# A change to a kernel

A Trainium2 kernel in Tile. Each change is traced through the code before it is run; then its result is given, and at the end why.

## The inputs

From the reference program:

~~~python
D_MODEL = 1024
BATCH = 1
SEQ = 256
DEPTH = 1
HEAD_DIM = 64
ROT_DIM = HEAD_DIM // 4
ROPE_THETA = 500000.0
QBLK = 128
DA_HEADS = 4
DA_V_DIM = 2 * HEAD_DIM
DA_QK_W = DA_HEADS * 2 * HEAD_DIM
DA_V_W = DA_HEADS * DA_V_DIM
DIL_PAIRS = ((128, 1), (512, 4), (2048, 16))
DIL_GROUPS = len(DIL_PAIRS)
DIL_HEADS = 8
DIL_W = DIL_HEADS * HEAD_DIM
IN_COLS = 2 * DA_QK_W + DA_V_W + 3 * DIL_GROUPS * DIL_W + 2 * D_MODEL
N_EXPERTS = 32
TOP_K = 4
D_FF = D_MODEL
SWIGLU_ALPHA = 1.702
SWIGLU_LIMIT = 7.0
MOE_BLK = 128
DN_ALPHA = (2 * DEPTH) ** 0.25
DN_BETA = (8 * DEPTH) ** -0.25
EPS = 1e-5
kernel_name = "hybrid_diffattn_dilated_moe_deepnorm"
_drawn_inputs = setup_inputs
def setup_inputs(seed: int = 0) -> dict:
    key = jax.random.key(seed)
    ks = jax.random.split(key, 24)
    f32 = jnp.float32
    L = DEPTH
    def nrm(k, shape, scale):
        return jax.random.normal(k, shape, f32) * scale
    return {
        "x": nrm(ks[0], (BATCH, SEQ, D_MODEL), 1.0),
        "w_in": nrm(ks[1], (L, D_MODEL, IN_COLS), D_MODEL ** -0.5),
        "b_gate": nrm(ks[2], (L, 2 * D_MODEL), 0.02),
        "lam_q1": nrm(ks[3], (L, HEAD_DIM), 0.1),
        "lam_k1": nrm(ks[4], (L, HEAD_DIM), 0.1),
        "lam_q2": nrm(ks[5], (L, HEAD_DIM), 0.1),
        "lam_k2": nrm(ks[6], (L, HEAD_DIM), 0.1),
        "subln_g": 1.0 + nrm(ks[7], (L, DA_V_DIM), 0.02),
        "w_oa": nrm(ks[8], (L, DA_V_W, D_MODEL), DA_V_W ** -0.5),
        "w_ob": nrm(ks[9], (L, DIL_W, D_MODEL), DIL_W ** -0.5),
        "w_o": nrm(ks[10], (L, D_MODEL, D_MODEL), DN_BETA * D_MODEL ** -0.5),
        "ln1_g": 1.0 + nrm(ks[11], (L, D_MODEL), 0.02),
        "ln1_b": nrm(ks[12], (L, D_MODEL), 0.02),
        "w_router": nrm(ks[13], (L, D_MODEL, N_EXPERTS), D_MODEL ** -0.5),
        "b_router": nrm(ks[14], (L, N_EXPERTS), 0.01),
        "w_gu": nrm(ks[15], (L, N_EXPERTS, D_MODEL, 2 * D_FF), D_MODEL ** -0.5),
        "b_gu": nrm(ks[16], (L, N_EXPERTS, 2 * D_FF), 0.02),
        "w_down": nrm(ks[17], (L, N_EXPERTS, D_FF, D_MODEL), DN_BETA * D_FF ** -0.5),
        "b_down": nrm(ks[18], (L, N_EXPERTS, D_MODEL), 0.02),
        "ln2_g": 1.0 + nrm(ks[19], (L, D_MODEL), 0.02),
        "ln2_b": nrm(ks[20], (L, D_MODEL), 0.02),
    }
def setup_inputs(seed=0):
    import zlib
    import numpy as np
    out = dict(_drawn_inputs(seed))
    spreads = {}
    factors = {'b_gate': 7.744,
     'lam_q1': 4.492,
     'lam_k1': 3.65,
     'lam_q2': 8.0,
     'subln_g': 5.358,
     'b_router': 4.492,
     'b_gu': 8.0,
     'b_down': 6.44,
     'ln2_g': 2.835,
     'ln2_b': 2.949}
    for name, (base, spread) in spreads.items():
        noise = np.random.default_rng([zlib.crc32(name.encode()), seed]).standard_normal(out[name].shape)
        drawn = base * np.exp(spread * noise) if base else spread * noise
        out[name] = __import__('jax').numpy.asarray(drawn.astype(out[name].dtype))
    for name, factor in factors.items():
        out[name] = (out[name] * factor).astype(out[name].dtype)
    return out
~~~

## The kernel

This version passes the check below. Parts that the changes do not touch are left out, as marked.

~~~python
from contextlib import ExitStack
import concourse.bass as bass
import concourse.tile as tile
from concourse import mybir
from concourse._compat import with_exitstack
F32 = mybir.dt.float32
F32R = mybir.dt.float32r
BF = mybir.dt.bfloat16
I32 = mybir.dt.int32
U32 = mybir.dt.uint32
AF = mybir.ActivationFunctionType
OP = mybir.AluOpType
AX = mybir.AxisListType
PSUM = bass.MemoryType.PSUM
T = 256
D = 1024
NE = 32
ALPHA = 2.0 ** 0.25
EPS = 1e-5
LAMBDA_INIT = 0.2
NEG = -1e30
TWO = {6: 2, 12: 3, 18: 4, 24: 5}
SCHED = [(0, 1), (1, 1)]
for _i in range(2, NE):
    SCHED.append((TWO[_i], 2) if _i in TWO else (_i + 4 - sum(p < _i for p in TWO), 1))
NST = 2
LATE = 20
AHEAD, PITCH = 3, 11
PARTS = (1, 4, 7, 8, 9, 11, 12)
FILLS = [(5, 6, 1), (7, 6, 1), (11, 7, 2), (12, 3, 2), (13, 2, 2), (13, 6, 1), (15, 3, 1), (18, 2, 2), (18, 5, 2)]
DIL = [(9, 5, "s00"), (9, 7, "s01"), (10, 0, "n00"), (10, 1, "s10"), (10, 2, "n01"), (10, 3, "s11"), (10, 4, "t0"),
       (10, 5, "n10", "u0"), (10, 6, "s20"), (10, 7, "n11"), (11, 0, "t1"), (11, 1, "u1", "s21"), (11, 2, "n20"),
       (11, 3, "s30"), (11, 4, "n21"), (11, 5, "s31"), (11, 6, "n30"), (11, 7, "n31"), (12, 2, "o0"), (12, 3, "t2"),
       (12, 4, "u2", "o1"), (12, 5, "t3"), (12, 6, "u3", "o2"), (12, 7, "o3")]
ORDER = [list(range(8)) + [8, 10, 9, 11], list(range(12))]
C_ID, C_IO = 0, 128
C_KEY, C_POS, C_CAP, C_IOE, C_FOLD = 256, 288, 320, 352, 384
C_KEYC, C_ECOL, C_NH = 416, 417, 418
NCONST = 419
C_TRI, C_CC, C_SS = 0, 128, 160
NFIRST = 192
@with_exitstack
def layer(ctx: ExitStack, tc: tile.TileContext, x_tok, x_t, wmix, b_gate, lam, subln, ln, lnc, w_r, b_r, *rest):
    nc = tc.nc
    EW, (b_down, consts, first, masks, out) = rest[:12], rest[12:]
    def bcast(ap):
        return bass.AP(tensor=ap.tensor, offset=ap.offset, ap=[[0, 128]] + [list(a) for a in ap.ap])
    cp = ctx.enter_context(tc.tile_pool(name="cp", bufs=1, side="left"))
    ringa = ctx.enter_context(tc.tile_pool(name="ringa", bufs=6, side="left"))
    xp = ctx.enter_context(tc.tile_pool(name="xp", bufs=1, side="right"))
    gp = ctx.enter_context(tc.tile_pool(name="gp", bufs=1, side="right"))
    xt = ringa.tile([128, 8, T], F32, tag="slot", name="xt")
    chunk0 = [ringa.tile([128, 2064], F32, tag="slot", name="w") for _ in range(2)]
    for k0, k1 in ((0, 1), (1, 2), (2, 4), (4, 6), (6, 8)):
        nc.sync.dma_start(xt[:, k0:k1], x_t[:, k0:k1])
        nc.sync.dma_start(chunk0[k0 // 4][:, k0 % 4 * 512:(k0 % 4 + k1 - k0) * 512], wmix[0, :, k0 * 512:k1 * 512])
    x1 = xp.tile([128, 2, D], F32)
    def wchunk(i):
        if i == 0:
            return chunk0
        w = [ringa.tile([128, 2064], F32, tag="slot", name="w") for _ in range(2)]
        for h in range(2):
            nc.sync.dma_start(w[h][:, 0:2048], wmix[i, :, h * 2048:h * 2048 + 2048])
        return w
    wch = {0: wchunk(0), 1: wchunk(1)}
    cst = cp.tile([128, NCONST], F32)
    nc.sync.dma_start(cst, consts)
    ident = cst[:, C_ID:C_ID + 128]
    mhalf = cst[:, C_NH:C_NH + 1]
    lrow = cp.tile([32, 128], F32)
    nc.sync.dma_start(lrow, ln)
    tri = cp.tile([128, 128], BF)
    ones = cp.tile([128, 128], BF)
    man = ctx.enter_context(tc.manual_schedule())
    nc.vector.memset(ones, 1.0)
    mix = ExitStack()
    att = ExitStack()
    mp = mix.enter_context(tc.tile_pool(name="mp", bufs=1, side="right"))
    ws = mix.enter_context(tc.tile_pool(name="ws", bufs=4, side="right"))
    att2 = ExitStack()
    early = ctx.enter_context(tc.tile_pool(name="ringe", bufs=2, side="left"))
    ap = att.enter_context(tc.tile_pool(name="ap", bufs=1, side="left"))
    sc = att2.enter_context(tc.tile_pool(name="sc", bufs=2, side="right"))
    ps1s = ExitStack()
    ps1 = ps1s.enter_context(tc.tile_pool(name="ps1", bufs=1, space=PSUM))
    cs1 = ap.tile([128, NFIRST], F32)
    nc.sync.dma_start(cs1, first)
    msk = ap.tile([128, 896], F32)
    nc.sync.dma_start(msk, masks)
    lamt = ap.tile([128, 4, 64], F32, name="lamt")
    slg = ap.tile([128, 128], F32, name="slg")
    nc.sync.dma_start(lamt.rearrange("p a d -> p (a d)"), bcast(lam))
    nc.sync.dma_start(slg, bcast(subln))
    def small(shape, name):
        return ws.tile(shape, F32, name=name, bufs=1)
    wr = small([128, 8, NE], "wr")
    brow = small([128, NE], "brow")
    csr = small([128, NE], "csr")
    wrg = small([128, 8, NE], "wrg")
    lg = small([128, 2, NE], "lg")
    lts = small([128, 128], "lts")
    eq = small([128, 2, 4, NE], "eq")
    bc = mp.tile([128, D], F32, tag="bc", name="bgate")
    def slots8(names, n):
        return [mp.tile([128, 2064], F32R, tag=f"a{i}", name=x)[:, 0:2048].rearrange("p (k t) -> p k t", k=n)
                for i, x in enumerate(names)]
    xh, xl = slots8(("xh", "xl"), 8)
    def split(h, l, src):
        nc.scalar.copy(h, src)
        nc.vector.tensor_tensor(l, src, h.bitcast(F32), op=OP.subtract)
    warm = ps1.tile([128, 128], F32, tag="s", name="warm", bufs=2)
    for i in range(31):
        nc.tensor.matmul(warm, ones, ones, start=i == 0, stop=i == 30)
    lsum = cp.tile([128, 4], F32)
    waiting = []
    def step(f):
        f()
        for d in waiting:
            d[0] -= 1
        due = [d for d in waiting if d[0] <= 0]
        waiting[:] = [d for d in waiting if d[0] > 0]
        for d in due:
            d[1]()
    def later(delay, f):
        waiting.append([delay, f])
    def drain():
        while waiting:
            waiting.pop(0)[1]()
    CH = [0, 1, 2, 3, 4, 6, 7, 9, 10, 5, 8, 11, 12, 16, 13, 14, 15, 17, 18, 19]
    SEQ = []
    for i in CH:
        SEQ += [(i, k, 0) for k in range(8)] if i < 16 else [(i, k, c) for c in range(2) for k in range(4)]
    parts, made = {}, [0]
    def fresh():
        h = ws.tile([128, 512], F32R, tag="wh", name="wh")
        l = ws.tile([128, 512], F32R, tag="wl", name="wl")
        return h, l
    def ahead(n):
        while made[0] < min(n, len(SEQ)):
            i, k, c = SEQ[made[0]]
            made[0] += 1
            if i == 0:
                split(xh[:, k], xl[:, k], xt[:, k])
            if (i, c) == (19, 0):
                if k % 2 == 0:
                    w3.append(gp.tile([128, 2, 2, 512], F32R, tag=f"g{2 + k // 2}", name="w3"))
                hl = w3[-1][:, k % 2, 0], w3[-1][:, k % 2, 1]
            else:
                hl = fresh()
            if i < 16:
                src = wch[i][k // 4][:, k % 4 * 512:k % 4 * 512 + 512]
            else:
                src = wch[i][c][:, k * 512:k * 512 + 512]
            split(*hl, src)
            parts[i, k, c] = hl
    w3 = []
    def tile_of(x, t):
        return x[..., t * 128:t * 128 + 128]
    def turn_of(x, t):
        return x[:, t:T:2]
    def classes(x):
        return x.rearrange("p (t c i) -> p c i t", t=2, c=4)
    def three(o, ah, al, hl, k, t, first, last, of=tile_of):
        h, l = of(ah[:, k], t), of(al[:, k], t)
        n = 0
        for o in o if isinstance(o, tuple) else (o,):
            cs = slice(n, n + o.shape[1])
            n = cs.stop
            nc.tensor.matmul(o, h, hl[0][:, cs], start=first, stop=False)
            nc.tensor.matmul(o, h, hl[1][:, cs], start=False, stop=False)
            nc.tensor.matmul(o, l, hl[0][:, cs], start=False, stop=last)
    def run(i, k, c, acc, ah, al, ka, first, last, of=tile_of):
        p = CH.index(i)
        s_ = SEQ.index((i, k, c)) % 8
        if s_ == (1 if p else 5) and p + 2 < len(CH):
            wch[CH[p + 2]] = wchunk(CH[p + 2])
        ahead(8 * p + s_ + 1 + AHEAD)
        def f():
            for t in range(2):
                three(acc[t], ah, al, parts[i, k, c], ka, t, first, last, of)
        step(f)
        for hook in hooks.get((p, s_), ()):
            hook()
    hooks = {}
    def at(p, s_, f):
        hooks.setdefault((p, s_), []).append(f)
    def proj(i, of=turn_of):
        acc = [ps1.tile([128, 512], F32, tag="acc", name="acc", bufs=4) for _ in range(2)]
        for k in range(8):
            run(i, k, 0, acc, xh, xl, k, k == 0, k == 7, of)
        return acc
    def proj_qk(i):
        acc = proj(i)
        stage[0] += 1
        q = qs[:, stage[0] % 2]
        for t in range(2):
            nc.scalar.copy(q[:, t], acc[t])
        qv = q.rearrange("p t (h e) -> p t h e", e=64)
        qT = ap.tile([128, 4, T], F32, tag="qkT", name="qT", bufs=6)
        def flip(t):
            p = ps1.tile([128, 4, 128], F32, tag="tp", name="tp", bufs=2)
            for c in range(4):
                nc.tensor.transpose(p[:, c], q[:, t, c * 128:c * 128 + 128], ident)
            nc.vector.tensor_copy(qT[:, :, t * 128:t * 128 + 128], p)
        for t in range(2):
            ra = ap.tile([128, 8, 16], F32, tag="ra", name="ra", bufs=2)
            rb = ap.tile([128, 8, 16], F32, tag="rb", name="rb", bufs=2)
            cc = cs1[:, C_CC + 16 * t:C_CC + 16 * t + 16][:, None, :].to_broadcast([128, 8, 16])
            s0 = cs1[:, C_SS + 16 * t:C_SS + 16 * t + 8][:, None, :].to_broadcast([128, 8, 8])
            s1 = cs1[:, C_SS + 16 * t + 8:C_SS + 16 * t + 16][:, None, :].to_broadcast([128, 8, 8])
            nc.gpsimd.tensor_tensor(ra, qv[:, t, :, 0:16], cc, op=OP.mult)
            nc.gpsimd.tensor_tensor(rb[:, :, 0:8], qv[:, t, :, 8:16], s0, op=OP.mult)
            nc.gpsimd.tensor_tensor(rb[:, :, 8:16], qv[:, t, :, 0:8], s1, op=OP.mult)
            nc.gpsimd.tensor_tensor(qv[:, t, :, 0:16], ra, rb, op=OP.add)
            later(3 + 2 * t, lambda t=t: flip(t))
        return qT
    def proj_v(i):
        acc = proj(i)
        v = vs[:, i > 2]
        for t in range(2):
            nc.scalar.copy(v[:, t], acc[t])
        return v
    def proj_vc(i, g):
        acc = proj(i, tile_of)
        for t in range(2):
            for u in range(2):
                def out(t=t, u=u):
                    nc.scalar.copy(vc[g * 64:g * 64 + 64, 2 * t + u], acc[t][u * 64:u * 64 + 64])
                later(1 + t, out) if t else out()
    def y_tile(i):
        return gp.tile([128, 2, 4, T], F32R, tag=f"g{i}", name=f"y{i}")
    ya, yb = y_tile(0), []
    qs = gp.tile([128, 2, 2, 512], F32, tag="g1", name="qs")
    vs = gp.tile([128, 2, 2, 512], F32, tag="g2", name="vs")
    stage = [0]
    vc = gp.tile([128, 4, 512], F32, tag="g3", name="vc")
    gates = []
    neglam = lsum[:, 3:4]
    def lambdas():
        scr = ap.tile([128, 64], F32, tag="ya", name="scr", bufs=2)
        for j in range(2):
            nc.vector.tensor_tensor_reduce(scr, lamt[:, 2 * j], lamt[:, 2 * j + 1], scale=1.0, scalar=0.0,
                                           op0=OP.mult, op1=OP.add, accum_out=lsum[:, j:j + 1])
        nc.scalar.activation(lsum[:, 0:2], lsum[:, 0:2], AF.Exp)
        nc.vector.tensor_scalar(lsum[:, 2:3], lsum[:, 0:1], lsum[:, 1:2], LAMBDA_INIT, op0=OP.subtract, op1=OP.add)
        nc.vector.tensor_scalar(neglam, lsum[:, 2:3], -1.0, None, op0=OP.mult)
        nc.vector.tensor_scalar(slg, slg, 1.0 - LAMBDA_INIT, None, op0=OP.mult)
        nc.vector.tensor_copy(tri, cs1[:, C_TRI:C_TRI + 128])
    def head(h):
        e = sc.tile([128, 2, 384], F32, tag="e", name="e", bufs=2)
        st = sc.tile([128, 16], F32, tag="st", name="st")
        of, MASK = (slice(0, 128), slice(128, 384)), (msk[:, 256:384], msk[:, 0:256])
        def scores(c):
            s = ps1.tile([128, 384], F32, tag="s", name="s", bufs=2)
            rs = slice(c * 64, c * 64 + 64)
            for t in range(2):
                nc.tensor.matmul(s[:, of[t]], tile_of(qa[rs, h], t), ka[rs, h, 0:128 + 128 * t], start=True, stop=True)
            for t in range(2):
                i = 2 * c + t
                nc.vector.tensor_tensor_reduce(e[:, c, of[t]], s[:, of[t]], MASK[t], scale=1.0, scalar=-3e38,
                                               op0=OP.add, op1=OP.max, accum_out=st[:, i:i + 1])
            nc.vector.tensor_scalar(st[:, 4 + 2 * c:6 + 2 * c], st[:, 2 * c:2 * c + 2], -0.125, None, op0=OP.mult)
            for t in range(2):
                i = 2 * c + t
                nc.scalar.activation(e[:, c, of[t]], e[:, c, of[t]], AF.Exp, bias=st[:, 4 + i:5 + i], scale=0.125,
                                     accum_out=st[:, 8 + i:9 + i])
        def difference():
            nc.vector.reciprocal(st[:, 12:16], st[:, 8:12])
            nc.vector.tensor_scalar(st[:, 14:16], st[:, 14:16], neglam, None, op0=OP.mult)
            for t in range(2):
                nc.vector.tensor_scalar(e[:, 1, of[t]], e[:, 1, of[t]], st[:, 14 + t:15 + t], None, op0=OP.mult)
                nc.vector.scalar_tensor_tensor(e[:, 0, of[t]], e[:, 0, of[t]], st[:, 12 + t:13 + t], e[:, 1, of[t]],
                                               op0=OP.mult, op1=OP.add)
        aT = sc.tile([128, 3, 128], F32, tag="pT", name="aT", bufs=2)
        yn = ap.tile([128, 2, 128], F32, tag="ya", name="yn", bufs=2)
        sq = sc.tile([128, 8], F32, tag="sq", name="sq")
        o = []
        def flip():
            p = ps1.tile([128, 3, 128], F32, tag="tp", name="tp", bufs=2)
            for k in range(3):
                nc.tensor.transpose(p[:, k], e[:, 0, k * 128:k * 128 + 128], ident)
            nc.scalar.copy(aT, p)
        def values():
            o.append(ps1.tile([128, 2, 128], F32, tag="s", name="o", bufs=2))
            for t in range(2):
                for k in range(1 + t):
                    nc.tensor.matmul(o[0][:, t], aT[:, t + k], va[:, k, h * 128:h * 128 + 128], start=k == 0, stop=k == t)
            for t in range(2):
                nc.scalar.activation(yn[:, t], o[0][:, t], AF.Square, accum_out=sq[:, t:t + 1])
        def norm():
            nc.vector.tensor_scalar(sq[:, 2:4], sq[:, 0:2], 1.0 / 128, EPS, op0=OP.mult, op1=OP.add)
            nc.gpsimd.tensor_tensor(sq[:, 4:6], sq[:, 2:4], mhalf.to_broadcast([128, 2]), op=OP.pow)
        def scaled():
            for t in range(2):
                nc.vector.scalar_tensor_tensor(yn[:, t], o[0][:, t], sq[:, 4 + t:5 + t], slg, op0=OP.mult, op1=OP.mult)
        def back():
            p = ps1.tile([128, 2, 128], F32, tag="tp", name="tp", bufs=2)
            for t in range(2):
                nc.tensor.transpose(p[:, t], yn[:, t], ident)
            split(ya[:, 0, h], ya[:, 1, h], p.rearrange("p a b -> p (a b)"))
        scores(0)
        for n, f in zip(PARTS, (lambda: scores(1), difference, flip, values, norm, scaled, back)):
            later(n, f)
    A = (ringa, "slot")
    G = [(gp, f"g{i}") for i in range(4)]
    SLOTS = ["e"] * 2 + ["b"] * 4 + ["c"] * 2 + [G[0], A, A, G[1], A, A, "d1", A, A, G[2], G[3], "d0", "d2"]
    NS = len(SLOTS)
    ITEMS = [(j, c) for j in range(NE) for c in ORDER[j >= LATE]]
    NORM = next(i for i in range(12 * (NE - 4), len(ITEMS)) if i % NS == SLOTS.index(G[0]))
    ITEMS.insert(NORM, "norm")
    chunks, src = {}, {}
    def slot(i, n):
        if i >= NORM + NS:
            i = NORM + 1 + (i - NORM - NS) % (NS - 1)
        s_ = SLOTS[i % NS]
        pool, tag = (rings[s_], "slot") if isinstance(s_, str) else s_
        return pool.tile([128, 2064], F32, tag=tag, name="w")[:, 0:n]
    def sources(j, idx):
        if j < NST:
            return [e[j] for e in EW]
        e = bass.ds(nc.sync.value_load(idx, min_val=0, max_val=NE - 1), 1)
        return [w[e].rearrange("o p f -> (o p) f") for w in EW]
    filled, rings, ring = [0], {"e": early}, ExitStack()
    def pool(name, bufs, side, st=ring):
        return st.enter_context(tc.tile_pool(name=name, bufs=bufs, side=side, reuse_waits="tile"))
    def scores_done():
        att.close()
        rings["b"] = pool("ringb", 4, "left")
    def fill():
# ... lines 330 to 337 left out
        if c == 0:
            src[j] = sources(j, order[0:1, j:j + 1] if j >= NST else None)
        n = 2048 if c else 2064
        w = slot(i, n)
        if j == NE - 1 and c > 9:
            for h in range(2):
                nc.sync.dma_start(w[:, h * 1024:h * 1024 + 1024].rearrange("p (k n) -> p k n", k=4),
                                  src[j][10 + h].rearrange("p (k n) -> p k n", k=4)[:, :, (c - 10) * 256:(c - 9) * 256])
        else:
            nc.sync.dma_start(w, src[j][c])
        chunks[j, c] = w
    at(11, 7, scores_done)
    for p, s_, n in FILLS:
        at(p, s_, lambda n=n: [fill() for _ in range(n)])
    qa = proj_qk(0)
    ka = proj_qk(1)
    at(2, 2, lambdas)
    va = proj_v(2)
    OFE = (slice(0, 256), slice(256, 640))
    def dilated_s(c, t):
        if t == 0:
            dil[c] = (sc.tile([128, 2, 640], F32, tag="e", name="ed", bufs=2),
                      sc.tile([128, 16], F32, tag="std", name="std", bufs=3))
        e, st = dil[c]
        n = 128 + 128 * t
        ss = [ps1.tile([128, n + 128], F32, tag="s", name="s", bufs=2) for _ in range(2)]
        for j in range(2):
            rs = slice(j * 64, j * 64 + 64)
            nc.tensor.matmul(ss[j][:, 0:n], tile_of(qg[0][rs, c], t), kg[0][rs, c, 0:n], start=True, stop=True)
            for g in range(2):
                for q in range(4):
                    nc.tensor.matmul(ss[j][32 * q:32 * q + 32, n + 64 * g:n + 64 * g + 64],
                                     qg[1 + g][rs, c, t * 128 + 32 * q:t * 128 + 32 * q + 32],
                                     classes(kg[1 + g][rs, c])[:, q], start=True, stop=True)
        for j in range(2):
            i = 2 * t + j
            x = e[:, j, OFE[t]]
            nc.vector.tensor_tensor_reduce(x, ss[j], msk[:, 256 + OFE[t].start:256 + OFE[t].stop], scale=1.0, scalar=-3e38,
                                           op0=OP.add, op1=OP.max, accum_out=st[:, i:i + 1])
            nc.vector.tensor_scalar(st[:, 4 + i:5 + i], st[:, i:i + 1], -0.125, None, op0=OP.mult)
            nc.scalar.activation(x, x, AF.Exp, bias=st[:, 4 + i:5 + i], scale=0.125, accum_out=st[:, 8 + i:9 + i])
    def dilated_n(c, t):
        e, st = dil[c]
        nc.vector.reciprocal(st[:, 12 + 2 * t:14 + 2 * t], st[:, 8 + 2 * t:10 + 2 * t])
        for j in range(2):
            nc.vector.tensor_scalar(e[:, j, OFE[t]], e[:, j, OFE[t]], st[:, 12 + 2 * t + j:13 + 2 * t + j], None,
                                    op0=OP.mult)
    def flips(c, js, ks):
        p = ps1.tile([128, len(js), len(ks), 128], F32, tag="tp", name="tp", bufs=2)
        for i, j in enumerate(js):
            for u, k in enumerate(ks):
                nc.tensor.transpose(p[:, i, u], dil[c][0][:, j, k * 128:k * 128 + 128], ident)
        to = dil[c, "T"][:, js[0]:js[-1] + 1, ks[0]:ks[-1] + 1]
        if js == (1,):
            nc.vector.tensor_copy(to, p)
        else:
            nc.scalar.copy(to, p)
    def dilated_t(c):
        dil[c, "T"] = sc.tile([128, 2, 5, 128], F32, tag="pT", name="eT", bufs=2)
        flips(c, (0, 1), (0, 1))
        flips(c, (0,), (2, 3, 4))
    def dilated_u(c):
        flips(c, (1,), (2, 3, 4))
    def dilated_o(c):
        eT = dil[c, "T"]
        if not c:
            yb.append(y_tile(1))
        o = ps1.tile([128, 2, 128], F32, tag="s", name="o", bufs=2)
        cs = [slice(c * 128 + j * 64, c * 128 + j * 64 + 64) for j in range(2)]
        for q in range(4):
            for j in range(2):
                nc.tensor.matmul(o[j * 64:j * 64 + 64, :, 32 * q:32 * q + 32], vc[:, q, cs[j]],
                                 eT[:, j, 1:5:3, 32 * q:32 * q + 32], start=q == 0, stop=False, skip_group_check=True)
        for t, k, m in ((0, 0, 0), (1, 0, 2), (1, 1, 3)):
            for j in range(2):
                nc.tensor.matmul(o[j * 64:j * 64 + 64, t], vg[:, k, cs[j]], eT[:, j, m], start=False, stop=m == 3,
                                 skip_group_check=True)
        split(yb[0][:, 0, c], yb[0][:, 1, c], o.rearrange("p a b -> p (a b)"))
    dilated = {"s": dilated_s, "n": dilated_n, "t": dilated_t, "u": dilated_u, "o": dilated_o}
    lncol = cp.tile([128, 2, 8], F32, name="lncol")
    def inputs():
        nc.sync.dma_start(bc, bcast(b_gate[0:D]))
        nc.sync.dma_start(x1, x_tok)
        nc.sync.dma_start(wr, w_r)
        nc.sync.dma_start(lncol, lnc)
        nc.sync.dma_start(brow, bcast(b_r))
    def router_sums():
        nc.gpsimd.tensor_tensor(wrg, wr, lncol[:, 0][:, :, None].to_broadcast([128, 8, NE]), op=OP.mult)
        p = ps1.tile([2, NE], F32, tag="s", name="gb", bufs=2)
        for k in range(8):
            nc.tensor.matmul(p, lncol[:, :, k], wr[:, k], start=k == 0, stop=k == 7)
        gb = small([2, NE], "gb")
        nc.vector.tensor_copy(gb, p)
        def rows():
            p = ps1.tile([128, 2, NE], F32, tag="s", name="bw", bufs=2)
            for i in range(2):
                nc.tensor.matmul(p[:, i], ident[0:2, i:i + 1].to_broadcast([2, 128]), gb, start=True, stop=True)
            nc.vector.tensor_scalar(csr, p[:, 0], -1.0, None, op0=OP.mult)
            nc.vector.tensor_tensor(brow, brow, p[:, 1], op=OP.add)
        later(2, rows)
    qg, kg, dil = [], [], {}
    for h in range(4):
        later(1 + PITCH * h, lambda h=h: head(h))
    at(6, 2, inputs)
    at(8, 2, router_sums)
    for p, s_, *what in DIL:
        at(p, s_, lambda what=what: [dilated[w[0]](*[int(a) for a in w[1:]]) for w in what])
    for g in range(3):
        qg.append(proj_qk(3 + 3 * g))
        kg.append(proj_qk(4 + 3 * g))
    vg = proj_v(5)
    proj_vc(8, 0)
    def proj_gate(g, bc):
        acc = proj(12 + g)
        if not g:
            gates.extend(gp.tile([128, 4, 512], F32, tag=f"g{i + 2}", name=f"gates{i}") for i in range(2))
        for t in range(2):
            to = acc[t] if g == 1 else gates[t][:, g]
            nc.vector.tensor_tensor(to, acc[t], bc[:, (g % 2) * 512:(g % 2) * 512 + 512], op=OP.add)
            nc.scalar.activation(to, to, AF.Tanh, scale=0.5)
        if g == 1:
            for t in range(2):
                y = gates[t][:, 1]
                nc.vector.scalar_tensor_tensor(y, acc[t], 1.0, y, op0=OP.add, op1=OP.mult)
    def accs():
        a = [[ps1.tile([128, 512], F32, tag="acc", name="acc", bufs=4) for _ in range(2)] for _ in range(2)]
        return [[a[c][t] for c in range(2)] for t in range(2)]
    m = [x.rearrange("p (u k) t -> p u k t", u=2) for x in slots8(("m0", "m1"), 8)]
    def gated(b, c, acc):
        for t in range(2):
            g = gates[t][:, 2 * b + c]
            nc.vector.scalar_tensor_tensor(g, g, 1.0, acc[t][c], op0=OP.add, op1=OP.mult)
        def flip(t):
            p = ps1.tile([128, 4, 128], F32, tag="tp", name="tp", bufs=2)
            for k in range(4):
                nc.tensor.transpose(p[:, k], gates[t][:, 2 + c, k * 128:k * 128 + 128], ident)
            ts = slice(t * 128, t * 128 + 128)
            h = m[c][:, 0, :, ts]
            nc.scalar.activation(h, p, AF.Copy, scale=0.5)
            nc.vector.scalar_tensor_tensor(m[c][:, 1, :, ts], p, 0.5, h.bitcast(F32), op0=OP.mult, op1=OP.subtract)
        if b:
            for t in range(2):
                g = gates[t][:, 2 + c]
                nc.vector.tensor_tensor(g, g, gates[t][:, c], op=OP.add)
                later(2 + t, lambda t=t: flip(t))
    def gated_product(b, yy):
        acc = accs()
        for c in range(2):
            for k in range(4):
                run(16 + b, k, c, [acc[t][c] for t in range(2)], yy[:, 0], yy[:, 1], k, k == 0, k == 3)
            if (b, c) != (0, 1):
                gated(b, c, acc)
            else:
                nc.scalar.copy(gates[0][:, 1], acc[0][1])
                nc.vector.tensor_copy(gates[1][:, 1], acc[1][1])
    proj_vc(11, 1)
    proj_gate(0, bc)
    att2.close()
    rings["c"] = pool("ringc", 2, "left")
    wk0 = pool("wk0", 1, "left")
    bc2 = wk0.tile([128, D], F32, tag="xg0", name="bgate")
    nc.sync.dma_start(bc2, bcast(b_gate[D:]))
    gated_product(0, ya)
    proj_gate(1, bc)
    proj_gate(2, bc2)
    proj_gate(3, bc2)
    gated_product(1, yb[0])
    acc = accs()
    acc[1][1] = acc[1][1][:, 0:256], ps1.tile([128, 256], F32, tag="s", name="acc", bufs=2)
    for c in range(2):
        for k in range(4):
            run(18, k, c, [acc[t][c] for t in range(2)], m[0][:, 0], m[0][:, 1], k, k == 0, False)
    top = cp.tile([128, 2, 8], F32)
    tix = cp.tile([128, 2, 8], U32)
    mkb = cp.tile([128, 2, NE], BF)
    io32 = cst[:, C_IOE:C_IOE + NE]
    rg = cp.tile([128, 4, NE], F32)
    zT0 = mp.tile([128, 2, 4, 128], F32, tag="bc", name="zT0")
    oh0 = wk0.tile([128, 2, 64 * NST], F32, tag="oh", name="oh0")
    mvs = [(cp.tile([128, 2 + t, 6], F32, name=f"bns{t}"),
            cp.tile([128, 5], F32, tag="mv", name="mv", bufs=2)) for t in range(2)]
    def normed(t, c0, c1, o):
        zs = x1[:, t, c0:c1]
        nc.vector.scalar_tensor_tensor(zs, zs, ALPHA, o, op0=OP.mult, op1=OP.add)
        nc.vector.bn_stats(mvs[t][0][:, (c0 + 256) // 512 if c0 < 768 else 2], x1[:, t, c0:c1])
    def norm_end(stt, mv):
        nc.vector.bn_aggr(mv[:, 0:2], stt)
        nc.vector.tensor_scalar(mv[:, 2:3], mv[:, 1:2], EPS, None, op0=OP.add)
        nc.gpsimd.tensor_tensor(mv[:, 3:4], mv[:, 2:3], mhalf, op=OP.pow)
    def norm_shift(mv):
        nc.vector.scalar_tensor_tensor(mv[:, 4:5], mv[:, 0:1], -1.0, mv[:, 3:4], op0=OP.mult, op1=OP.mult)
    def norm_rows(t):
        mv = mvs[t][1]
        for c in range(2):
            z = x1[:, t, c * 512:c * 512 + 512]
            nc.scalar.activation(z, z, AF.Identity, bias=mv[:, 4:5], scale=mv[:, 3:4])
    def flip_rows(t, k0, n, zT):
        p = ps1.tile([128, n, 128], F32, tag="tp", name="tp", bufs=2)
        for k in range(n):
            nc.tensor.transpose(p[:, k], x1[:, t, (k0 + k) * 128:(k0 + k) * 128 + 128], ident)
        nc.scalar.copy(zT, p)
        return zT
    lp = ps1.tile([128, 4, NE], F32, tag="s", name="lp", bufs=2)
    def into(i, l, r, start=False):
        nc.tensor.matmul(lp[:, i], l, r, start=start, stop=True, skip_group_check=True)
    def logits(lt, zT, k0):
        for k in range(zT.shape[1]):
            o = lt[32 * k:32 * k + 32, :]
            nc.tensor.matmul(o, wrg[:, k0 + k], zT[:, k], start=k0 == 0, stop=k0 > 0, skip_group_check=True)
    def logits_end(t, zT=None, k0=8):
        into(t, lts, cst[:, C_FOLD:C_FOLD + NE], t == 0)
        for k in range(k0, 8):
            into(t, zT[:, k], wrg[:, k])
    def top4(t):
        mv = mvs[t][1]
        nc.vector.scalar_tensor_tensor(lg[:, t], csr, mv[:, 0:1], lp[:, t], op0=OP.mult, op1=OP.add)
        nc.vector.scalar_tensor_tensor(lg[:, t], lg[:, t], mv[:, 3:4], brow, op0=OP.mult, op1=OP.add)
        nc.vector.max(top[:, t], lg[:, t])
        nc.vector.max_index(tix[:, t], top[:, t], lg[:, t])
        nc.vector.tensor_tensor(eq[:, t], io32[:, None, :].to_broadcast([128, 4, NE]),
                                tix[:, t, 0:4][:, :, None].to_broadcast([128, 4, NE]), op=OP.is_equal)
        with nc.allow_low_precision("zeros and ones"):
            nc.vector.tensor_reduce(mkb[:, t], eq[:, t].rearrange("p j e -> p e j"), axis=AX.X, op=OP.add)
    def ranks(t):
        if t:
            into(3, ones, mkb[:, 0])
        into(2 + t, tri, mkb[:, t])
    def places(t):
        nc.vector.scalar_tensor_tensor(rg[:, t], lp[:, 2 + t], 1.0, mkb[:, t], op0=OP.add, op1=OP.mult)
        nc.vector.tensor_tensor(oh0[:, t].rearrange("p (j i) -> p j i", j=NST),
                                cst[:, C_IO:C_IO + 64][:, None, :].to_broadcast([128, NST, 64]),
                                rg[:, t, 0:NST][:, :, None].to_broadcast([128, NST, 64]), op=OP.is_equal)
    def first_rows(t, ks):
        for k in ks:
            nc.tensor.matmul(xg0p[k % 4][:, k // 4], x1[:, t, k * 128:k * 128 + 128], oh0[:, t],
                             start=t == 0 and k < 4, stop=t == 1, skip_group_check=True)
    def first_out(k):
        g, b = lncol[:, 0, k:k + 1], lncol[:, 1, k:k + 1]
        if k % 2:
            nc.scalar.activation(xg0[:, k], xg0p[k % 4][:, k // 4], AF.Identity, bias=b, scale=g)
        else:
            nc.vector.tensor_scalar(xg0[:, k], xg0p[k % 4][:, k // 4], g, b, op0=OP.mult, op1=OP.add)
    assert not waiting
    ahead(len(SEQ))
    def w_o(t, c, ks, h=None):
        for k in ks:
            hl = parts[19, k, c]
            o = acc[t][c]
            if h is not None:
                o, hl = o[h], [x[:, h * 256:h * 256 + 256] for x in hl]
            three(o, m[1][:, 0], m[1][:, 1], hl, k, t, False, k == 3)
    zT1 = wk0.tile([128, 8, 128], F32, tag="xg0", name="zT1")
# ... lines 590 to 599 left out
    lt = ps1.tile([128, 128], F32, tag="acc", name="lt", bufs=4)
# ... lines 601 to 603 left out
    logits(lt, zT0[:, 1], 4)
    nc.scalar.copy(lts, lt)
    w_o(1, 1, range(2), 0)
    logits_end(0)
# ... lines 608 to 612 left out
    lt = ps1.tile([128, 128], F32, tag="acc", name="lt", bufs=4)
# ... lines 614 to 620 left out
    logits(lt, zT1[:, 4:6], 4)
    nc.scalar.copy(lts, lt)
    normed(1, 768, 1024, acc[1][1][1])
    norm_end(*mvs[1])
    flip_rows(1, 6, 2, zT1[:, 6:8])
    xg0p = [ps1.tile([128, 2, 128], F32, tag="acc", name="xgp0", bufs=4) for _ in range(4)]
# ... lines 627 to 634 left out
    xg0 = wk0.tile([128, 8, 64 * NST], F32, tag="xg0", name="xg0")
# ... lines 636 to 638 left out
    def second_rows(k):
        first_rows(1, [k])
        first_out(k)
# ... lines 642 to 646 left out
    def spread(which, i):
        p = ps1.tile([128, 512], F32, tag="tp", name="lnp", bufs=2)
        for q in range(4):
            r = 16 * which + 4 * i + q
            nc.tensor.matmul(p[:, q * 128:q * 128 + 128], ident[0:32, r:r + 1].to_broadcast([32, 128]), lrow,
                             start=True, stop=True)
        return p
    def norm_spread():
        w = chunks["norm"]
        for i in range(4):
            later(3 + 3 * i, lambda i=i: nc.scalar.copy(w[:, i * 512:i * 512 + 512], spread(1, i)))
    def onehot(rank, oh):
        for t in range(2):
            nc.vector.tensor_scalar(oh[:, t], cst[:, C_IO:C_IO + 64], rank[t], None, op0=OP.is_equal)
    def weighted(rank, gate):
        og = wk.tile([128, 2, 128], F32, tag="og", name="og")
        for t in range(2):
            nc.vector.tensor_scalar(og[:, t], cst[:, C_IO:C_IO + 128], rank[t], gate[t], op0=OP.is_equal, op1=OP.mult)
        ogT = wk.tile([128, 2, 128], F32, tag="ogT", name="ogT", bufs=2)
        def flip():
            p = ps1.tile([128, 2, 128], F32, tag="tp", name="ogp", bufs=2)
            for t in range(2):
                nc.tensor.transpose(p[:, t], og[:, t], ident)
            nc.scalar.copy(ogT, p)
        later(2, flip)
        return ogT
    xgs = [(wk0, "xg0"), (wk, "xg")]
    def gather(oh, n):
        xgs.append(xgs.pop(0))
        xg = xgs[-1][0].tile([128, 8, 128], F32, tag=xgs[-1][1], name="xg")
        def half(k):
            p = ps1.tile([128, 4, 128], F32, tag="tp", name="xgp", bufs=2)
            for i in range(4):
                for t in range(2):
                    nc.tensor.matmul(p[:, i, 0:n], x1[:, t, (k + i) * 128:(k + i) * 128 + 128], oh[:, t, 0:n],
                                     start=t == 0, stop=t == 1)
            nc.vector.tensor_copy(xg[:, k:k + 4, 0:n], p[:, :, 0:n])
        later(1, lambda: half(0))
        later(2, lambda: half(4))
        return xg
    def bias_of(w):
        bias = cp.tile([128, 16], F32, tag="bgu", name="bgu", bufs=3)
        nc.gpsimd.tensor_copy(bias, w[:, 2048:2064])
        return bias
    def expert_in(ws_, xg, b, n, done, between=None):
        g = ps1.tile([128, 512], F32, tag="s", name="gu", bufs=2)
        def pair(k):
            for u in range(2):
                o = k % 2 * 1024 + u * 512
                nc.tensor.matmul(g[u * 64:u * 64 + 64, :], xg[:, k, b * 64:b * 64 + 64], ws_(4 * n + k // 2)[:, o:o + 512],
                                 start=k == 0, stop=k == 7)
        for k in range(8):
            step(lambda: pair(k))
            if done and k % 2:
                done()
            if between and 0 < k < 5:
                between(k + 3)
        return g
    def expert_in_end(bias, g, n, act, delay):
        bias = bias[:, 8 * n:8 * n + 8].rearrange("p (c u) -> p c u", u=2)
        gt = wk.tile([128, 512], F32, tag="gt", name="gt", bufs=2)
        nc.scalar.copy(gt, g)
        def flip():
            p = ps1.tile([128, 4, 2, 64], F32, tag="tp", name="gup", bufs=2)
            for c in range(4):
                nc.tensor.transpose(p[:, c].rearrange("p u s -> p (u s)"), gt[:, c * 128:c * 128 + 128], ident)
            h = wk.tile([128, 4, 2, 64], F32, tag="h", name="h")
            a = act[:, 4 * n:4 * n + 4]
            nc.vector.tensor_tensor(h, p, bias[:, :, :, None].to_broadcast([128, 4, 2, 64]), op=OP.add)
            nc.vector.tensor_scalar(h[:, :, 0], h[:, :, 0], 7.0, None, op0=OP.min)
            nc.scalar.activation(a, h[:, :, 0], AF.Sigmoid, scale=1.702)
            nc.vector.tensor_scalar(h[:, :, 1], h[:, :, 1], 7.0, -7.0, op0=OP.min, op1=OP.max)
            nc.vector.tensor_tensor(a, a, h[:, :, 0], op=OP.mult)
            nc.vector.scalar_tensor_tensor(a, h[:, :, 1], 1.0, a, op0=OP.add, op1=OP.mult)
        if delay:
            later(delay, flip)
        else:
            flip()
    def back(d, ogT, n, cs, ended=None, delay=2):
        dn = wk.tile([128, 512], F32, tag="gt", name="ds_", bufs=2)
        nc.scalar.copy(dn[:, cs], d[:, cs])
        def add():
            for t in range(2):
                add_to_y(ogT[:, t], dn[:, cs], t, n, cs)
                if ended:
                    ended(t, n, cs)
        later(delay, add)
    def expert_out(ws_, act, ogT, done, late, last=False):
        d = [None, None]
        def pair(c, k):
            n = c // 2 - 4
            for u in range(2):
                o = (k % 4 + u) * 512
                nc.tensor.matmul(d[n][u * 64:u * 64 + 64, :], act[:, k + u], ws_(c)[:, o:o + 512],
                                 start=k == 0, stop=k == 6)
        def quarter(c, k, cs):
            for u in range(2):
                o = (k + u) * 256
                nc.tensor.matmul(d[1][u * 64:u * 64 + 64, cs], act[:, k + u], ws_(c)[:, o:o + 256],
                                 start=k == 0, stop=k == 6, skip_group_check=True)
        for c in ORDER[late][8:]:
            n, h = divmod(c - 8, 2)
            if h == 0 or last and n:
                d[n] = ps1.tile([128, 512], F32, tag="s", name="dn", bufs=2)
            if last and n:
                cs = slice(h * 256, h * 256 + 256)
                for k in range(0, 8, 2):
                    step(lambda: quarter(c, k, cs))
                back(d[n], ogT, n, cs, last_norm, 4 - 2 * h)
                continue
            for k in (4 * h, 4 * h + 2):
                step(lambda: pair(c, k))
            if done:
                done()
            if h:
                back(d[n], ogT, n, slice(0, 512), last_norm if last else None)
    y = [[ps1.tile([128, 512], F32, tag="acc", name="y", bufs=4) for _ in range(2)] for _ in range(2)]
    touched = set()
    def add_to_y(lhs, rhs, t, n, cs=slice(0, 512)):
        nc.tensor.matmul(y[t][n][:, cs], lhs, rhs, start=(t, n) not in touched, stop=False, skip_group_check=True)
        touched.add((t, n))
    def cols(a, k, j):
        return [a[:, k + t, j:j + 1] for t in range(2)]
    def rank(j, b):
        if b == 0:
            return cols(rgs, 0, j)
        r = cp.tile([128, 2], F32, tag="rk", name="rk", bufs=4)
        nc.vector.tensor_scalar(r, rgs[:, 0:2, j], 64.0 * b, None, op0=OP.subtract)
        return [r[:, t:t + 1] for t in range(2)]
    key = cp.tile([128, NE], F32)
    col = cp.tile([NE, 4], F32)
    cmp = cp.tile([NE, NE], F32)
    perm = cp.tile([NE, NE], F32)
    oc = cp.tile([128, 2, NE], F32)
    order = cp.tile([128, NE], I32)
    gw = cp.tile([128, 2, 4], F32)
    gs = cp.tile([128, 8], F32)
    rgT = cp.tile([NE, 4, 128], F32)
    rgs = cp.tile([128, 4, NE], F32)
    cap = cst[:, C_CAP:C_CAP + NE]
    cums = cp.tile([128, 2, 1 + NE], F32)
    cum = cums[:, 1]
    nov = cp.tile([128, 1], I32)
    cnt = cp.tile([128, 1], F32)
    def sort_a():
        p = ps1.tile([128, 2, NE], F32, tag="tp", name="cn", bufs=2)
        nc.tensor.matmul(p[:, 0], ones, mkb[:, 0], start=True, stop=False)
        nc.tensor.matmul(p[:, 0], ones, mkb[:, 1], start=False, stop=True)
        nc.tensor.matmul(p[0:NE, 1, 0:1], mkb[:, 0], ones[:, 0:1], start=True, stop=False)
        nc.tensor.matmul(p[0:NE, 1, 0:1], mkb[:, 1], ones[:, 0:1], start=False, stop=True)
        nc.vector.scalar_tensor_tensor(key, p[:, 0], 32.0, cst[:, C_KEY:C_KEY + NE], op0=OP.mult, op1=OP.add)
        nc.vector.tensor_copy(col[:, 3:4], p[0:NE, 1, 0:1])
        nc.vector.tensor_scalar(col[:, 0:1], col[:, 3:4], 32.0, cst[0:NE, C_KEYC:C_KEYC + 1], op0=OP.mult, op1=OP.add)
        nc.vector.tensor_scalar(cmp, key[0:NE], col[:, 0:1], None, op0=OP.is_gt)
        nc.vector.tensor_reduce(col[:, 1:2], cmp, axis=AX.X, op=OP.add)
        nc.vector.tensor_scalar(perm, cst[0:NE, C_POS:C_POS + NE], col[:, 1:2], None, op0=OP.is_equal)
    def sort_b():
        p = ps1.tile([128, 2, NE], F32, tag="tp", name="po", bufs=2)
        nc.tensor.matmul(p[:, 0], cst[0:NE, C_ECOL:C_ECOL + 1].to_broadcast([NE, 128]), perm, start=True, stop=True)
        nc.tensor.matmul(p[:, 1], col[:, 3:4].to_broadcast([NE, 128]), perm, start=True, stop=True)
        nc.vector.tensor_copy(oc, p)
        nc.vector.tensor_copy(order, oc[:, 0])
    def gates_of_four():
        nc.vector.tensor_scalar(gs[:, 0:2], top[:, :, 0], -1.0, None, op0=OP.mult)
        for t in range(2):
            nc.scalar.activation(gw[:, t], top[:, t, 0:4], AF.Exp, bias=gs[:, t:t + 1], accum_out=gs[:, 2 + t:3 + t])
        nc.vector.reciprocal(gs[:, 4:6], gs[:, 2:4])
        for t in range(2):
            nc.vector.tensor_scalar(gw[:, t], gw[:, t], gs[:, 4 + t:5 + t], None, op0=OP.mult)
            nc.vector.tensor_tensor(eq[:, t], eq[:, t], gw[:, t][:, :, None].to_broadcast([128, 4, NE]), op=OP.mult)
            nc.vector.tensor_reduce(rg[:, 2 + t], eq[:, t].rearrange("p j e -> p e j"), axis=AX.X, op=OP.add)
    def sort_c():
        p = ps1.tile([NE, 4, 128], F32, tag="tp", name="prt", bufs=2)
        for j in range(4):
            nc.tensor.transpose(p[:, j], rg[:, j], ident)
        nc.vector.tensor_copy(rgT, p)
    def sort_d():
        p = ps1.tile([128, 4, NE], F32, tag="tp", name="prs", bufs=2)
        for j in range(4):
            nc.tensor.matmul(p[:, j], rgT[:, j], perm, start=True, stop=True)
        nc.vector.tensor_copy(rgs, p)
    def scale_rows():
        def part(c, i):
            p = spread(0, 2 * i + c)
            for t in range(2):
                z = x1[:, t, c * 512:c * 512 + 512]
                nc.vector.tensor_tensor(z, z, p, op=(OP.mult, OP.add)[i])
        for c in range(2):
            for i in range(2):
                later(9 + 4 * c + 2 * i, lambda c=c, i=i: part(c, i))
    def overflow():
        ov = wk.tile([128, 4, NE], F32, tag="h", name="ov")
# ... lines 839 to 852 left out
    while filled[0] < NS:
        fill()
    later(3, sort_a)
    later(1, gates_of_four)
    later(6, sort_b)
    later(7, sort_c)
    later(8, sort_d)
    scale_rows()
    later(8, overflow)
    blocks = [(j, b) for j, (_, nb) in enumerate(SCHED) for b in range(nb)]
    place = {(j, 0): (xg0, j) for j in range(NST)}
    def prepare(j):
        for b in range(SCHED[j][1]):
            if (j, b) not in place:
                i = blocks.index((j, b))
                two = blocks[i:i + 2]
                oh = wk0.tile([128, 2, 128], F32, tag="oh", name="oh")
                for i, jb in enumerate(two):
                    onehot(rank(*jb), oh[:, :, i * 64:i * 64 + 64])
                xg = gather(oh, 64 * len(two))
                for i, jb in enumerate(two):
                    place[jb] = (xg, i)
    def residual():
        aid = wk0.tile([128, 128], F32, tag="oh", name="aid")
        nc.vector.tensor_scalar(aid, ident, ALPHA, None, op0=OP.mult)
        for t in range(2):
            for n in range(2):
                later(2 + 2 * t + n, lambda t=t, n=n: (add_to_y(rgT[:, 2 + t], bdn[:, n * 512:n * 512 + 512], t, n),
                                           add_to_y(aid, x1[:, t, n * 512:n * 512 + 512], t, n)))
    stt = [cp.tile([128, 3, 6], F32, tag="bns2", name="bns2", bufs=2) for _ in range(2)]
    mv = [cp.tile([128, 5], F32, tag="mv", name="mv", bufs=2) for _ in range(2)]
    def last_norm(t, n, cs):
        i = n + cs.start // 256
        nc.vector.bn_stats(stt[t][:, i], y[t][n][:, cs])
        if i == 2:
            norm_end(stt[t], mv[t])
            if t == 0:
                nc.gpsimd.tensor_scalar(mv[0][:, 4:5], mv[0][:, 0:1], mv[0][:, 3:4], -1.0, op0=OP.mult, op1=OP.mult)
    for j, (_, nb) in enumerate(SCHED):
        late = j >= LATE
        def of_j(c):
            return chunks[j, c]
        acts = [wk.tile([128, 8, 64], F32, tag="act", name="act", bufs=2) for _ in range(nb)]
# ... lines 896 to 899 left out
        for n in range(2):
            for b in range(nb):
                done = fill if b == nb - 1 else None
                g = expert_in(of_j, *place[j, b], n, done, second_rows if j + n == 0 else None)
                expert_in_end(bias, g, n, acts[b], 0 if j == NE - 1 else 1 if late else 2)
                if n == 0:
                    ogTs.append(weighted(rank(j, b), cols(rgs, 2, j)))
            if n == 0 and j == 0:
                bdn = wk.tile([NE, D], F32, tag="xg", name="bdn")
                nc.sync.dma_start(bdn, b_down)
            if n == 0 and j == 1:
                residual()
            if n == 1 and j + 1 < NE:
                prepare(j + 1)
        for b in range(nb):
            expert_out(of_j, acts[b], ogTs[b], fill if b == nb - 1 else None, late, j == NE - 1)
    drain()
    lnt = chunks["norm"]
    n_over = nc.values_load(nov[0:1, 0:1], min_val=0, max_val=48)
    with tc.If(n_over > 0):
        with tc.For_i(0, n_over, 1):
            sel = wk.tile([128, 3, NE], F32, tag="og", name="sel")
            val = cp.tile([128, 8], F32, tag="val", name="val")
            ei = cp.tile([128, 1], I32, tag="ei", name="ei")
# ... lines 924 to 936 left out
            for c in range(12):
                n = 2048 if c else 2064
                w12.append(slot(9 + c, n))
                nc.sync.dma_start(w12[c], sr[c])
            oh = wk0.tile([128, 2, 128], F32, tag="oh", name="oh")
# ... lines 942 to 946 left out
            act = wk.tile([128, 8, 64], F32, tag="act", name="act", bufs=2)
# ... lines 948 to 956 left out
    def out_piece(t, c0, c1):
        nc.sync.dma_start(out[t, :, c0:c1], x1[:, t, c0:c1])
# ... lines 959 to 984 left out
    def half(w):
        return w.reshape(4, 128, 2, 512).transpose(1, 2, 0, 3).reshape(1, 128, 4096)
# ... lines 987 to 1040 left out
_ARGS = ["x_tok", "x_t", "wmix", "b_gate", "lam", "subln", "ln", "lnc", "w_r", "b_r"] + [
    f"wg{c}" for c in range(8)] + [f"wd{c}" for c in range(4)] + ["b_down", "consts", "first", "masks"]
def kernel(**inputs):
# ... lines 1044 to 1049 left out
    for name in _ARGS:
        a = np.ascontiguousarray(laid[name])
        arrays[f"in_{name}_dram"] = a
        args.append(nc.dram_tensor(f"in_{name}_dram", a.shape, mybir.dt.from_np(a.dtype), kind="ExternalInput").ap())
    args.append(nc.dram_tensor("out_0_dram", (2, 128, D), F32, kind="ExternalOutput").ap())
# ... lines 1055 to 1062 left out
~~~

## The check

Each version is built for the chip and then run in the instruction-level simulator with its race detector on. The run must end, and the outputs must be finite and agree with the reference within bounds. A version can fail by a data race, a semaphore race, a deadlock, NaN or inf, wrong values, a read of memory that it has not written, or a refusal by the build. The simulator fills memory that was never written with NaN and refuses most reads of bytes that still belong to an earlier tile. Tile gives a tile its slot at its first write; tiles of one tag take their slots in the order in which the code first writes them, while other ready work may be reordered; a deadlock over slots is found when the kernel is built.

## Change 1, to the kernel above

~~~diff
--- before.py
+++ after.py
@@ -26,12 +26,10 @@
 NST = 2
 LATE = 20
 AHEAD, PITCH = 3, 11
-PARTS = (1, 4, 7, 8, 9, 11, 12)
+PARTS = (2, 5, 8, 9, 10, 12, 13)
 FILLS = [(5, 6, 1), (7, 6, 1), (11, 7, 2), (12, 3, 2), (13, 2, 2), (13, 6, 1), (15, 3, 1), (18, 2, 2), (18, 5, 2)]
-DIL = [(9, 5, "s00"), (9, 7, "s01"), (10, 0, "n00"), (10, 1, "s10"), (10, 2, "n01"), (10, 3, "s11"), (10, 4, "t0"),
-       (10, 5, "n10", "u0"), (10, 6, "s20"), (10, 7, "n11"), (11, 0, "t1"), (11, 1, "u1", "s21"), (11, 2, "n20"),
-       (11, 3, "s30"), (11, 4, "n21"), (11, 5, "s31"), (11, 6, "n30"), (11, 7, "n31"), (12, 2, "o0"), (12, 3, "t2"),
-       (12, 4, "u2", "o1"), (12, 5, "t3"), (12, 6, "u3", "o2"), (12, 7, "o3")]
+DIL = """77 s00; 79 n00 s01; 81 n01; 82 s10; 83 t0; 84 n10 u0 s11; 86 n11 s20; 88 t1 n20 s21; 89 u1; 90 n21 s30;
+    92 n30 s31; 94 n31; 98 o0; 99 t2; 100 u2 o1; 101 t3; 102 u3 o2; 103 o3"""
 ORDER = [list(range(8)) + [8, 10, 9, 11], list(range(12))]
 C_ID, C_IO = 0, 128
 C_KEY, C_POS, C_CAP, C_IOE, C_FOLD = 256, 288, 320, 352, 384
@@ -226,7 +224,7 @@
             for u in range(2):
                 def out(t=t, u=u):
                     nc.scalar.copy(vc[g * 64:g * 64 + 64, 2 * t + u], acc[t][u * 64:u * 64 + 64])
-                later(1 + t, out) if t else out()
+                later(4 * t + 2 * u, out) if t + u else out()
     def y_tile(i):
         return gp.tile([128, 2, 4, T], F32R, tag=f"g{i}", name=f"y{i}")
     ya, yb = y_tile(0), []
@@ -440,8 +438,9 @@
         later(1 + PITCH * h, lambda h=h: head(h))
     at(6, 2, inputs)
     at(8, 2, router_sums)
-    for p, s_, *what in DIL:
-        at(p, s_, lambda what=what: [dilated[w[0]](*[int(a) for a in w[1:]]) for w in what])
+    for one in DIL.split(";"):
+        i, *what = one.split()
+        at(int(i) // 8, int(i) % 8, lambda what=what: [dilated[w[0]](*[int(a) for a in w[1:]]) for w in what])
     for g in range(3):
         qg.append(proj_qk(3 + 3 * g))
         kg.append(proj_qk(4 + 3 * g))
~~~

### Trace

1. Hunks in order.
   - `PARTS` becomes `(2, 5, 8, 9, 10, 12, 13)`: each stage of `head` after `scores(0)` comes one step later. It touches PSUM tags "s" and "tp", and SBUF tags "e", "st", "pT", "ya", "sq", among others.
   - `DIL` becomes a string of flat step numbers. It moves the `dilated_*` stages, on tags "s", "tp", "e", "std", "pT" and on `vc`, `vg`, `yb`.
   - `proj_vc`: the four copies from `acc` (PSUM tag "acc", bufs=4) into `vc` (tag "g3") get delays `4 * t + 2 * u`, with the first one immediate.
   - The hook loop parses the string and registers at `(int(i) // 8, int(i) % 8)`.

2. Parsing. `DIL.split(";")` gives entries such as " 90 n21 s30", and `one.split()` drops blanks and the newline. "77" gives (9, 5), and "98" gives (12, 2). The lambda binds `what=what`. The letters s, n, t, u, o are keys of `dilated`, and digits follow. All 8 s, 8 n, 4 t, 4 u and 4 o entries are present. This closes.

3. Step clock. `run` calls `step(f)`, which emits the matmuls, decrements every delay and runs those due; only after that do the hooks of `(p, s_)` run. With flat index 8p + s, `later(d, f)` called after index i runs inside index i + d. From `CH`, chunk 5 is p=9, chunk 8 is p=10, chunk 11 is p=11 and chunk 12 is p=12.

4. `head` timing. The heads are registered after index 23 with delays 1, 12, 23, 34, so head h starts at T = 24, 35, 46, 57. Within one head: scores(1) T+2, difference T+5, flip T+8, values T+9, norm T+10, scaled T+12, back T+13. Each consumer still follows its producer. `e` of one head is last read at T+8, before the next head but one at T+22 needs its slot. The last `back` is at 70, before the `att.close()` hook at 95.

5. PSUM "s" across heads. `o` is written at T+9 and last read by `scaled` at T+12. The next head's scores(0) comes at T+11, and its scores(1) at T+13. At T+11 the other slot is free, since s1 was consumed at T+2; at T+13 `o` has been read. This closes.

6. Does `router_sums` collide with head 3? `o` of head 3 is now written at 66. The hook at (8, 2), also index 66, then writes "gb" into the other slot, and `nc.vector.tensor_copy(gb, p)` frees that slot. `rows` runs at 68 and writes "bw", while `scaled` has moved from 68 to 69. So "bw" is written while `o` is live. A slot is handed out from the free ones at first write, and the slot of "gb" is free, so "bw" fits there. Under a strict rotation it would wait for `scaled`, which sits behind the reads of "bw" on VectorE. That would be a cycle, but slots come from a free pool, so this remains a small risk only.

7. `dilated` s, n, t, u order.
   - c=0: s00 at 77, n00 and s01 at 79 (n first), n01 at 81, t0 at 83, u0 at 84.
   - c=1: s10 82, s11 84 (after u0), n10 84, n11 86, t1 88, u1 89.
   - c=2: s20 86, s21 88, n20 88, n21 90, t2 99, u2 100.
   - c=3: s30 90, s31 92, n30 92, n31 94, t3 101, u3 102.
   - n00 uses columns 8:10 and 12:14 of `std`, written at 77; n20 at 88 uses those of s20 at 86. Each n follows its s.

8. Slots of those stages. `ed` has two buffers: s20 at 86 takes the slot of c=0, last read by u0 at 84; s30 at 90 takes that of c=1, last read by u1 at 89. `std` has three: s30 takes c=0's, last read at 81. `eT` has two: t2 at 99 follows o0 at 98, and t3 at 101 follows o1 at 100. The last use of `msk` and `qkT` is s31 at 92, before `att.close()` at 95. `kg[2]` is flipped at 74 and 76, before 77. All close.

9. `proj_vc` and the "acc" tag. For chunk 8, which ends at 87, the copies run at once, then at 89, 91 and 93. Chunk 11 at 88 takes the other pair; chunk 12 at 96 takes the pair of chunk 8, read by 93. For chunk 11, which ends at 95, the copies run at once, then at 97, 99 and 101. The product at 104 takes its pair afterwards. The accumulators are safe.

10. Are the `vc` writes complete before their readers? The write is `nc.scalar.copy(vc[g * 64:g * 64 + 64, 2 * t + u], acc[t][u * 64:u * 64 + 64])`. For g=1 the partitions are 64–127:
    - q=0 (t=0, u=0): after index 95.
    - q=1 (t=0, u=1): delay 2, index 97.
    - q=2 (t=1, u=0): delay 4, index 99.
    - q=3 (t=1, u=1): delay 6, index 101.

11. The reader: `98 o0` hooks `dilated_o(0)` at (12, 2). Its loop `for q in range(4)` emits a matmul with `vc[:, q, cs[j]]`, all 128 partitions, for q = 0..3. At index 98 the waiting delays are 4−3 = 1 for q=2 and 6−3 = 3 for q=3, so neither copy has been emitted. Before the change both t=1 copies ran at 97, one index before o0.

12. Could something else have written those bytes, or could Tile order the copy first? `vc` is the first tile of tag "g3" in `gp`, a pool opened at the start. Chunk 8 (g=0) writes partitions 0–63 only. Nothing else writes `vc`, and no memset exists. Dependencies follow the emitted order: a copy emitted after the matmul becomes a write after a read and waits for it. So the matmuls of o0 for q=2 and q=3 read partitions 64–127 of `vc[:, 2]` and `vc[:, 3]` before any write. o1 at 100 likewise reads q=3 early; o2 at 102 and o3 at 103 come after 101. Those bytes hold the NaN fill. The Trainium skill's TensorE page has each cell multiply and sum across K, so a small factor in `eT` would not mask them.

13. Remaining places. `gates` first writes "g2" and "g3" after index 103, behind the o3 hook of 103, so `vc` and `vs` are not overwritten early. `yb` takes "g1" at 98, long after `qs` was last read at 76. As for `assert not waiting`, the delays changed here are long spent by p=18.

14. Weighing. The early read by o0 is fixed by emission order and holds on every schedule. The "bw" slot question is only possible, and a free slot answers it. The forecast is failure by a read of never-written bytes of `vc` at o0; NaN in `yb` would be its consequence.

Verdict before the run: it reads memory that it has not written, or goes out of bounds (chance of passing: 4 in 100).

### Result

The version read memory that it had not written, or went out of bounds.

~~~text
RuntimeError: Attempt to read data for sbuf tensor vc_166 (id: 34) accessed memory that's partially uninitialized
~~~

## Trying a fix

Steps 10 to 12 found this fault. The message's vc_166 is the tile `vc`, and "partially uninitialized" fits partitions 64-127 of its classes 2 and 3, whose copies come at 99 and 101, after the read by `98 o0`. The number 166 and id 34 only name the tensor.

~~~diff
--- before.py
+++ after.py
@@ -225,5 +225,5 @@
                 def out(t=t, u=u):
                     nc.scalar.copy(vc[g * 64:g * 64 + 64, 2 * t + u], acc[t][u * 64:u * 64 + 64])
-                later(4 * t + 2 * u, out) if t + u else out()
+                later(2 * t + u, out) if t + u else out()
     def y_tile(i):
         return gp.tile([128, 2, 4, T], F32R, tag=f"g{i}", name=f"y{i}")
~~~

The chunk 11 copies now fall at 95, 96, 97 and 98; at 98 `step` emits the copy before the `o0` hook, so all of `vc` is written first. They stay spread over separate steps, and each accumulator is released no later than under the change. The "bw" slot doubt did not stop this build. What remains is a fault after `o0` that the first one hid, though the slots of `eT`, `ed` and `gates` recount cleanly. Chance of passing: 93 in 100.

The patched version passed the check.

The run confirms that the patch cures the fault, and `o1` at 100 is covered too; the patched version was not run on a chip. It gives up half the spacing: copies come one step apart instead of two. For chunk 8, now copied by 90 instead of 93, that was not needed, since `o0` at 98 leaves room for the wider delays. The other hunks passed together with it.

## Why change 1 failed

The deciding rule comes from the code: emission order fixes who writes first, and a copy emitted after its reader can only wait for it. In the kernel that passed, `later(1 + t, out) if t else out()` emitted the last copies of `proj_vc(11, 1)` one index before `o0`.

A chip would be harmed (not run): the matmuls would contract whatever bytes lay in those partitions of `vc`, giving wrong sums in `yb` with no error.

The trace in hindsight. Steps 10 to 12 decided it, and their indices recount exactly.

Step 7 is false in "columns 8:10 and 12:14 of `std`, written at 77": `s00` writes 8:10 at 77, while `n00` itself writes 12:14 at 79 by `reciprocal`. The order it closes still holds.

Step 6 left a doubt about slot choice. The first run got past the build to a read of `vc`, so no slot cycle stopped it. The patched version keeps that overlap of "bw" with `o` of head 3 and passed.

To carry over. When copies into a shared tile are spread over later steps, compare the index of each copy with the index of the first hook that reads any of the bytes it writes. At an equal index the copy is in time here, because `step` emits the due copies before the hooks of that index run.
